# A change to a kernel

A Trainium2 kernel in raw Bass. Each change is traced through the code before it is run; then its result is given, and at the end why.

## The inputs

From the reference program:

~~~python
D_MODEL = 1024
BATCH = 1
SEQ = 512
DEPTH = 1
DEC_BATCH = 8
DEC_SEQ = 1
PAST_LEN = 2048
PAGE_SIZE = 128
N_META = 16
M_HEADS = 4
M_DK = D_MODEL // (2 * M_HEADS)
M_DV = D_MODEL // (2 * M_HEADS)
M_WIDTH = M_HEADS * M_DV
M_CHUNK = 64
A_HD = 64
A_HEADS = D_MODEL // (2 * A_HD)
A_KV_HEADS = 2
A_GROUP = A_HEADS // A_KV_HEADS
A_WIDTH = A_HEADS * A_HD
WINDOW = 128
A_BLOCK = 128
MIX_WIDTH = M_WIDTH + A_WIDTH
REL_BUCKETS = 32
REL_MAX_DIST = 128
N_EXPERTS = 32
TOP_K = 4
D_FF = D_MODEL
SWIGLU_LIMIT = 7.0
SWIGLU_ALPHA = 1.702
MOE_BLOCK = 256
DN_ALPHA = (2.0 * DEPTH) ** 0.25
DN_BETA = (8.0 * DEPTH) ** -0.25
LN_EPS = 1e-5
IN_WIDTHS = (M_HEADS * M_DK, M_HEADS * M_DK, M_WIDTH, M_WIDTH, M_HEADS, M_HEADS,
             A_WIDTH, A_KV_HEADS * A_HD, A_KV_HEADS * A_HD)
N_IN = sum(IN_WIDTHS)
F32 = jnp.float32
kernel_name = 'hymba_mlstm_swa_moe_decode_step'
~~~

The reference program's inputs, by name, type and shape:

~~~text
x_prompt: float32 [1, 512, 1024]
x_sample: float32 [8, 1, 1024]
cache_swa_k: float32 [1, 8, 128, 2, 64]
cache_swa_v: float32 [1, 8, 128, 2, 64]
state_mlstm_C: float32 [1, 8, 4, 128, 128]
state_mlstm_n: float32 [1, 8, 4, 128]
state_mlstm_m: float32 [1, 8, 4]
meta_tokens: float32 [16, 1024]
rel_bias: float32 [32, 8]
w_in: float32 [1, 1024, 2824]
b_igate: float32 [1, 4]
b_fgate: float32 [1, 4]
attn_sinks: float32 [1, 8]
g_mlstm_out: float32 [1, 512]
g_attn_out: float32 [1, 512]
w_out: float32 [1, 1024, 1024]
ln1_g: float32 [1, 1024]
ln1_b: float32 [1, 1024]
w_router: float32 [1, 1024, 32]
b_router: float32 [1, 32]
w_moe1: float32 [1, 32, 1024, 2048]
b_moe1: float32 [1, 32, 2048]
w_moe2: float32 [1, 32, 1024, 1024]
b_moe2: float32 [1, 32, 1024]
ln2_g: float32 [1, 1024]
ln2_b: float32 [1, 1024]
~~~

## The kernel

This version passes the check below. Parts that the changes do not touch are left out, as marked.

~~~python
from contextlib import ExitStack
import numpy as np
import concourse.bass as bass
from concourse import mybir
ALU = mybir.AluOpType
ACT = mybir.ActivationFunctionType
F32 = mybir.dt.float32
I32 = mybir.dt.int32
U32 = mybir.dt.uint32
AX = mybir.AxisListType.X
P = 128
D = 1024
KT = D // P
SEQ, NS, NM = 512, 8, 16
NT = SEQ // P
META = 32
SM = META + NM
COLS = SEQ + SM
H, DV = 4, 128
HA, G, HD = 8, 4, 64
# ... lines 21 to 38 left out
ALPHA = 2.0 ** 0.25
EPS = 1e-5
TILES = (NT, 0, 1, 2, 3)
# ... lines 42 to 46 left out
CH = 256
# ... lines 48 to 53 left out
HALF = COLS // 2
# ... lines 55 to 57 left out
def small(tt):
    return tt == NT
# ... lines 60 to 69 left out
    for tt in range(NT + 1):
# ... lines 71 to 91 left out
UNIT_BANK = [u % BANKS_A if u < EARLY_UNITS else 6 + (u - EARLY_UNITS) % 2 for u in range(len(PLAN))]
# ... lines 93 to 104 left out
        return max(unit_index(kind, c, tt) for tt in range(NT + 1)) + 1
# ... lines 106 to 108 left out
def unit_index(*key):
    return [u[:3] for u in PLAN].index(key)
# ... lines 111 to 115 left out
    use = sum(g < len(XBUF[b]) and XBUF[b][g] == XBUF[a % ROUND][g] for b in range(a % ROUND + 1))
# ... lines 117 to 120 left out
    use = sum(g < GROUPS[i] for i in range(a)) if a >= 0 else -(g < GROUPS[a])
    return j * (16 * YUSE[g]) + 16 * (PRIME + use)
class Chain:
    def __init__(self, eng, sem):
        self.eng, self.sem, self.count, self.base, self.start, self.per_round = eng, sem, {}, {}, {}, {}
    def __call__(self, ins, sem=None, wait=True):
        s = self.sem if sem is None else sem
# ... lines 128 to 143 left out
def decoder_layer(nc, x_prompt, x_sample, cache_k, cache_v, st_C, st_n, st_m, meta, rel_bias, w_in, b_ig, b_fg,
# ... lines 145 to 157 left out
    with ctx:
        def sb(name, n, dt=F32):
            return ctx.enter_context(nc.sbuf_tensor(name, [P, n], dt))
        def sem(name):
            return ctx.enter_context(nc.semaphore(name))
        ring = ctx.enter_context(nc.sbuf_tensor("ring", [P, RING, 2048], F32))
        X = ctx.enter_context(nc.sbuf_tensor("X", [P, NT + 1, D], F32))
        mix = ctx.enter_context(nc.sbuf_tensor("mix", [P, NT + 1, D], F32))
        xT_t = sb("xT", KT * COLS)
        qmT = ctx.enter_context(nc.sbuf_tensor("qmT", [P, H, COLS], F32))
        kmT = ctx.enter_context(nc.sbuf_tensor("kmT", [P, H, COLS], F32))
        kn = ctx.enter_context(nc.sbuf_tensor("kn", [P, NT + 1, 512], F32))
        vaug = ctx.enter_context(nc.sbuf_tensor("vaug", [P, NT + 1, H * (DV + 1)], F32))
        kva = ctx.enter_context(nc.sbuf_tensor("kva", [P, NT + 1, CH], F32))
        kaT = sb("kaT", COLS)
        cst = ctx.enter_context(nc.sbuf_tensor("cst", [P, 4, P], F32))
        ident, strict, causal, ones = (cst[:, i, :] for i in range(4))
# ... lines 175 to 177 left out
        def sml(n, rows=P):
            a = small_at[0]
            small_at[0] += n
            assert small_at[0] <= 1280
            return sm_t[0:rows, a:a + n]
        def chunk(s):
            return ring[:, s, :].rearrange("p (k n) -> p k n", k=KT)
        def rowpair(s):
            return slot(s).rearrange("p (k n) -> p k n", k=2)
        def slot(s):
# ... lines 188 to 191 left out
            return X[:, 2 * (s - RING - 2):2 * (s - RING - 2) + 2, :].rearrange("p t n -> p (t n)")
        xT = xT_t[:, :].rearrange("p (k n) -> p k n", k=KT)
# ... lines 194 to 202 left out
        wgp = ring[:, 10, 1584:1584 + 288].rearrange("p (k n) -> p k n", k=KT)
        wgs = ring[:, 10, 1872:1936].rearrange("p (k n) -> p k n", k=KT)
        ra, rb, rc = (ring[0:4, 11, COLS * i:COLS * (i + 1)] for i in range(3))
        WV, CT, NUM = (ring[:, 11, 516 * i:516 * (i + 1)].rearrange("p (h c) -> p h c", h=H) for i in range(3))
        Ssb = ring[:, 11, :].rearrange("p (h n) -> p h n", h=HA)
        Pm = mix[:, 0:NT, 512:1024].rearrange("p n (h t) -> p h n t", h=H)
        PTa = xT_t[:, 0:2048].rearrange("p (k q) -> p k q", q=P)
# ... lines 210 to 220 stand in the diff
        blank = knf[0:32, 3 * RELW + HA:3 * RELW + HA + 4 * LISTG].rearrange("p (g w) -> p g w", w=4)
        b1q, b1b = knf[:, 0:512], knf[:, 512:1024]
        mf = mix[:, :, :].rearrange("p t n -> p (t n)")
        xg = [mf[:, 256 * i:256 * i + 256] for i in range(6)]
        xgT = [mf[:, 1536 + 256 * i:1792 + 256 * i] for i in range(6)]
        aT = [mf[:, 3072 + 256 * i:3328 + 256 * i] for i in range(2)]
        ysb = [mf[32 * i:32 * i + 32, 3584:4608] for i in range(4)]
        ht = mf[:, 4608:5120]
        qf = qmT[:, :, :].rearrange("p h n -> p (h n)")
        gt, sg = qf[:, 0:256], qf[:, 256:512]
        lt = [qf[:, 512 + 256 * i:768 + 256 * i] for i in range(2)]
        vf = vaug[:, :, :].rearrange("p t n -> p (t n)")
# ... lines 233 to 244 left out
        x1T = vf[:, 1472:2496].rearrange("p (k n) -> p k n", k=KT)
        times128 = vf[0:1, 1456:1460]
        cmpq, cmpo = (knf[0:1, 1024 + OVER * E * i:1024 + OVER * E * (i + 1)].rearrange("p (r e) -> p r e", e=E) for i in range(2))
        b2sb = kva[:, :, :].rearrange("p t n -> p (t n)")[0:E, 0:1024]
        GTT = kaT[0:E, 0:NTOK]
        zb = [ring[:, i // 2, 1024 * (i % 2):1024 * (i % 2) + 1024] for i in range(NT + 1)]
        qaS = sml(4 * NS).rearrange("p (c b) -> p c b", c=4)
        Me = sml(5 * H).rearrange("p (n h) -> p n h", h=H)
        wg = sml(5 * H).rearrange("p (n h) -> p n h", h=H)
        dec = sml(NT * H).rearrange("p (n h) -> p n h", h=H)
        wint = sml(NT * H).rearrange("p (n h) -> p n h", h=H)
        emt = sml(NT * H).rearrange("p (n h) -> p n h", h=H)
# ... lines 257 to 263 stand in the diff
        sinkb = sml(8)
        den4 = sml(8)
        mx8 = sml(8)
        nmx8 = sml(8)
        sum8 = sml(8)
        esk = sml(8)
# ... lines 270 to 275 left out
        NUMS = sml(32).rearrange("p (b h) -> p b h", h=H)
        STs = sml(64)
        PTs = sml(64)
        bSs = sml(128, 64)
        sks = sml(4, 64)
        OTs = sml(64, 64)
# ... lines 282 to 287 stand in the diff
        nbias = sml(1)
        top8 = sml(40).rearrange("p (t k) -> p t k", k=8)
        idx8 = sml(40).rearrange("p (t k) -> p t k", k=8)
        idxf = sml(20).rearrange("p (t k) -> p t k", k=TOPK)
        gat = sml(20).rearrange("p (t k) -> p t k", k=TOPK)
# ... lines 293 to 301 left out
        tabf = knf[0:1, 1024 + 2 * OVER * E:1024 + 2 * OVER * E + 2 * (AHEAD + OVER)].rearrange("p (c j) -> p c j", c=2)
# ... lines 303 to 305 left out
        PS = ctx.enter_context(nc.psum_tensor("PS", [P, 8, 512], F32))
        def bank(i):
            return PS[:, i, :]
        def heads(b0):
            return PS[:, b0:b0 + 2, :].rearrange("p b (h c) -> p (b h) c", c=256)[:, :, 0:DV + 1]
        cst_in, relw_out, band_in, wg_in, gb_in = (sem(n) for n in ("cst_in", "relw_out", "band_in", "wg_in", "gb_in"))
        ch_in, cv_in, cnew_in, bs_in, state_in = (sem(n) for n in ("ch_in", "cv_in", "cnew_in", "bs_in", "state_in"))
        router_in, ln_in, b1_in, b2_in = (sem(n) for n in ("router_in", "ln_in", "b1_in", "b2_in"))
        zeroed, prompt_C_out, ns_done, shift_out, state_out, x1_out = (sem(n) for n in ("zeroed", "prompt_C_out", "ns_done", "shift_out", "state_out", "x1_out"))
        unit_mm, unit_act, unit_dve, dve_chain, act_chain = (sem(n) for n in ("unit_mm", "unit_act", "unit_dve", "dve_chain", "act_chain"))
        pool_chain, rel_mm, rel_done, wg_ready, gate_abs, gate_ln = (sem(n) for n in ("pool_chain", "rel_mm", "rel_done", "wg_ready", "gate_abs", "gate_ln"))
# ... lines 317 to 323 stand in the diff
        rms_pow, rms_scaled, mt_mm, mt_cp, op_mm, ln_stat = (sem(n) for n in ("rms_pow", "rms_scaled", "mt_mm", "mt_cp", "op_mm", "ln_stat"))
        ln_pow, x1_done, x1_mm, x1_cp = (sem(n) for n in ("ln_pow", "x1_done", "x1_mm", "x1_cp"))
        lg_mm, lg_done, iota_done, top_done = (sem(n) for n in ("lg_mm", "lg_done", "iota_done", "top_done"))
        gexp_done, sel_ready, rank_mm, order_ready, extra_ready = (sem(n) for n in ("gexp_done", "sel_ready", "rank_mm", "order_ready", "extra_ready"))
        place_ready, table_set, table_out, idx_ready = (sem(n) for n in ("place_ready", "table_set", "table_out", "idx_ready"))
        count_mm, order_hot, order_mm = (sem(n) for n in ("count_mm", "order_hot", "order_mm"))
        list_in = [sem("list_in0"), sem("list_in1")]
        xt_mm, xt_ready, chunk_used, l1_mm = (sem(n) for n in ("xt_mm", "xt_ready", "chunk_used", "l1_mm"))
        g_ready, sig_ready, a_ready, turn_mm, turn_ready = (sem(n) for n in ("g_ready", "sig_ready", "a_ready", "turn_mm", "turn_ready"))
        l2_mm, y_done, b1_shuf = (sem(n) for n in ("l2_mm", "y_done", "b1_shuf"))
        xg_in = [sem(f"xg_in{i}") for i in range(6)]
        y_out = [sem(f"y_out{i}") for i in range(4)]
        gt_mm, gt_cp, b2_mm, y_ready = (sem(n) for n in ("gt_mm", "gt_cp", "b2_mm", "y_ready"))
        f_done, y_set, f_chain = (sem(n) for n in ("f_done", "y_set", "f_chain"))
        s_abc, s_scaled, gt_ready = sem("s_abc"), sem("s_scaled"), sem("gt_ready")
        steps = sem("steps")
        x_in = [sem(f"x_in{i}") for i in range(NT + 1)]
        slot_in = [sem(f"slot_in{i}") for i in range(SLOTS)]
        fin_out = sem("fin_out")
# ... lines 343 to 348 left out
        def _(sp):
            for tt in range(NT):
                sp.dma_start(X[:, tt, :], xp[:, tt, :]).then_inc(x_in[tt], 16)
            sp.wait_ge(zeroed, 1)
            sp.dma_start(X[0:NS, NT, :], x_sample.rearrange("b o d -> (b o) d")).then_inc(x_in[NT], 16)
            sp.dma_start(X[META:SM, NT, :], meta).then_inc(x_in[NT], 16)
            for s, (kind, col) in enumerate(CHUNKS):
                if s >= STREAM:
                    sp.wait_ge(unit_mm, chunk_units(s - STREAM))
                if kind != "a":
                    sp.dma_start(chunk(s % STREAM), w_in_v[:, :, col:col + CH]).then_inc(slot_in[s % STREAM], 16)
                else:
                    first = 2 * (s - 7)
                    for m in range(2):
                        for kv in range(2):
                            a = col + HD * (first + m + G * kv)
                            sp.dma_start(chunk(s % STREAM)[:, :, P * m + HD * kv:P * m + HD * kv + HD],
                                         w_in_v[:, :, a:a + HD]).then_inc(slot_in[s % STREAM], 16)
            for i in range(4):
                s = len(CHUNKS) + i
                sp.wait_ge(unit_mm, chunk_units(s - STREAM))
# ... lines 370 to 380 left out
            for c in range(2):
                sp.wait_ge(unit_mm, chunk_units(9 + c))
                load_chunk(0, c, W1[c])
            sp.wait_ge(at_out, 2 * NT)
            sp.wait_ge(s_att, 1)
            sp.wait_ge(state_out, 16 * 7)
            sp.wait_ge(prompt_C_out, 32)
# ... lines 388 to 393 stand in the diff
                load_chunk(0, c, W1[c])
            def load_list(e, a, m, first=None):
                n = GROUPS[a]
                src = table[bass.ds(e, 1), :, 0:n, :] if first is None else table[bass.ds(e, 1), :, bass.ds(first, n), :]
                sp.dma_start(raw[a].rearrange("p g w -> p (g w)"),
                             src.rearrange("e i g w -> e i (g w)").to_broadcast([4, 32, 4 * n])).then_inc(list_in[m % 2], 16)
# ... lines 400 to 491 left out
            for tt in range(NT + 1):
                r = NS if small(tt) else P
                sp.dma_start(zb[tt][0:r, :], y_dram[P * tt:P * tt + r, :]).then_inc(x_in[tt], 16)
            for tt in range(NT + 1):
                sp.wait_ge(f_done, tt + 1)
                if small(tt):
# ... lines 498 to 502 left out
        def _(pool):
# ... lines 504 to 509 left out
            dma(table.rearrange("e i g w -> i e (g w)"),
                blank.rearrange("p g w -> p (g w)").unsqueeze(1).to_broadcast([32, E, 4 * LISTG])).then_inc(table_set, 16)
            dma(rel_c, rel_consts).then_inc(rel_in, 16)
            dma(relt, rel_bias).then_inc(rel_in, 16)
            with nc.allow_non_contiguous_dma(reason="a few small columns"):
# ... lines 515 to 517 left out
                dma(gcol[:, 0:4], g_m.rearrange("o (c p) -> p (o c)", p=P)).then_inc(gb_in, 16)
                dma(gcol[:, 4:8], g_a.rearrange("o (c p) -> p (o c)", p=P)).then_inc(gb_in, 16)
                dma(sinkb, bass.AP(sinks.tensor, 0, [[0, P], [1, HA]])).then_inc(gb_in, 16)
                for kv in range(2):
                    for b in range(NS):
                        r0 = 32 * kv + G * b
                        dma(sks[r0:r0 + G, 0:1], bass.AP(sinks.tensor, G * kv, [[1, G], [1, 1]])).then_inc(gb_in, 16)
# ... lines 525 to 535 left out
            pool.wait_ge(unit_dve, emptied(unit_index("kv", 0, NT) + 1, "dve"))
            for b in range(NS):
                dma(cK[P - 1:P, b, :], kva[b:b + 1, NT, 0:P]).then_inc(cnew_in, 16)
                dma(cV[P - 1:P, b, :], kva[b:b + 1, NT, P:2 * P]).then_inc(cnew_in, 16)
            dma(ks_out[0, :, P - 1].rearrange("b h d -> b (h d)"), kva[0:NS, NT, 0:P]).then_inc(state_out, 16)
            dma(vs_out[0, :, P - 1].rearrange("b h d -> b (h d)"), kva[0:NS, NT, P:2 * P]).then_inc(state_out, 16)
            dma(kp_out[0, 0].rearrange("k h d -> k (h d)"), kva[:, NT - 1, 0:P]).then_inc(state_out, 16)
            dma(vp_out[0, 0].rearrange("k h d -> k (h d)"), kva[:, NT - 1, P:2 * P]).then_inc(state_out, 16)
# ... lines 544 to 546 left out
            for kv in range(2):
                for b in range(NS):
                    r0 = 32 * kv + G * b
                    dma(bSs[r0:r0 + G, :], band_dram[G * kv:G * kv + G, P - 1, P:2 * P]).then_inc(bs_in, 16)
# ... lines 551 to 554 left out
            for b in range(NS):
                Cb = Cst[:, H * b:H * b + H, :]
                nc.gpsimd.tensor_tensor(Cb, Cb, abc[:, b, :].unsqueeze(2).to_broadcast([P, H, DV]),
                                        ALU.mult).then_inc(s_scaled, 1)
            pool.wait_ge(unit_mm, max(chunk_units(c) for c in range(len(CHUNKS))))
# ... lines 560 to 566 left out
            pool.wait_ge(s_hdone, 1)
            dma(ns_out.rearrange("o b h d -> (o b) (h d)"), nsb).then_inc(ns_done, 16)
            dma(Cs_out.rearrange("o b h v d -> v (o b h) d"), Cst).then_inc(state_out, 16)
            dma(lng, bass.AP(ln1_g.tensor, 0, [[0, P], [1, D]])).then_inc(ln_in, 16)
            dma(lnb, bass.AP(ln1_b.tensor, 0, [[0, P], [1, D]])).then_inc(ln_in, 16)
            link(nc.gpsimd.memset(powc, -0.5), wait=False)
# ... lines 573 to 583 stand in the diff
                if i:
                    pool.wait_ge(x1_done, i)
                link(nc.gpsimd.tensor_scalar(rstd[0:r], bag[0:r, 1:2], 1.0, EPS, ALU.mult, ALU.add))
                nc.gpsimd.tensor_tensor(rstd[0:r], rstd[0:r], powc[0:r, 0:1], ALU.pow).then_inc(ln_pow, 1)
            def keep_rows(i):
                tt = TILES[i]
                r = NS if small(tt) else P
                pool.wait_ge(x1_done, i + 1)
                dma(x1_dram[P * tt:P * tt + r, :], X[0:r, tt, :]).then_inc(x1_out, 16)
            def list_tokens(i):
                tt = TILES[i]
                r = NS if small(tt) else P
                pool.wait_ge(place_ready, i + 1)
                for k in range(TOPK):
# ... lines 598 to 605 stand in the diff
                if i >= 2:
                    list_tokens(i - 2)
                keep_rows(i)
            list_tokens(NT - 1)
            list_tokens(NT)
            dma(lng, bass.AP(ln2_g.tensor, 0, [[0, P], [1, D]])).then_inc(ln_in, 16)
# ... lines 612 to 651 left out
            for tt in range(NT + 1):
                r = NS if small(tt) else P
# ... lines 654 to 656 left out
                o = rs2[0:r, tt % 2, 0:1]
                link(nc.gpsimd.tensor_scalar(o, bag[0:r, 2 * (tt % 2) + 1:2 * (tt % 2) + 2], 1.0, EPS, ALU.mult, ALU.add))
                nc.gpsimd.tensor_tensor(o, o, powc[0:r, 0:1], ALU.pow).then_inc(ln_pow, 1)
        @block.scalar
        def _(act):
            link = Chain(act, act_chain)
            def empty(kind, a, b):
                u = unit_index(kind, a, b)
# ... lines 665 to 667 left out
                act.wait_ge(unit_mm, u + 1)
# ... lines 669 to 673 left out
                elif kind == "o":
                    r = rows_of(b)
                    ins = nc.scalar.activation(mix[0:r, b, CH * (a - O0):CH * (a - O0) + CH], src[0:r, 0:CH], ACT.Sigmoid)
                elif kind == "v":
                    r = rows_of(b)
                    h0 = 2 * (a - 1)
                    ins = nc.scalar.copy(vaug[0:r, b, :].rearrange("p (h c) -> p h c", h=H)[:, h0:h0 + 2, 0:DV],
                                         src[0:r, 0:CH].rearrange("p (h c) -> p h c", h=2))
                elif kind == "k":
                    ins = nc.scalar.mul(kmT[:, a - K0, 0:HALF], src[:, 0:HALF], float(DV) ** -0.5)
                elif kind == "q":
                    ins = nc.scalar.copy(qmT[:, a - Q0, 0:HALF], src[:, 0:HALF])
# ... lines 686 to 694 left out
            def empty_until(first, *key):
                last = unit_index(*key)
# ... lines 697 to 721 left out
            nc.scalar.activation(SEx, SEx, ACT.Exp, bias=sks[:, 1:2], accum_out=sks[:, 2:3])
            nc.scalar.activation(sks[:, 3:4], sks[:, 0:1], ACT.Exp, bias=sks[:, 1:2]).then_inc(s_aexp, 1)
            def exp_scores(i):
                hs = slice(4 * (i % 2), 4 * (i % 2) + 4)
                act.wait_ge(at_max, i + 1)
                for h in range(4 * (i % 2), 4 * (i % 2) + 4):
                    nc.scalar.activation(Ssb[:, h, :], Ssb[:, h, :], ACT.Exp, bias=nmx8[:, h:h + 1],
                                         accum_out=sum8[:, h:h + 1])
                nc.scalar.activation(esk[:, hs], esk[:, hs], ACT.Exp).then_inc(at_exp, 1)
            def turned_weights(i):
                act.wait_ge(at_tr, i + 1)
                if i >= 2:
                    act.wait_ge(at_pv, i - 1)
                kk = 8 * (i % 2)
                v = PS[:, 4 + 2 * (i % 2):6 + 2 * (i % 2), :].rearrange("p b (k q) -> p (b k) q", q=P)
                if i < 2:
                    nc.scalar.copy(PTa[0:SM, kk:kk + 8:2, :], v[0:SM, 0::2, :])
# ... lines 739 to 770 stand in the diff
                    ins.then_inc(sproj_cp, 1)
            for i in range(NT + 1):
                tt = TILES[i]
                r = NS if small(tt) else P
                act.wait_ge(top_done, i + 1)
                nc.scalar.activation(gat[0:r, tt, :], top8[0:r, tt, 0:TOPK], ACT.Exp, bias=ntop[0:r, tt:tt + 1],
                                     accum_out=gsum[0:r, tt:tt + 1]).then_inc(gexp_done, 1)
# ... lines 778 to 790 left out
            def weighted(group, a, g, free):
                act.wait_ge(l2_mm, group + (g + 1))
                act.wait_ge(y_out[g], free)
                for t in range(4):
                    ins = nc.scalar.mul(ysb[g][:, 256 * t:256 * t + 256], bank(BANK0[a] + g)[32 * t:32 * t + 32, 0:256],
# ... lines 796 to 811 left out
            for tt in range(NT + 1):
                r = NS if small(tt) else P
                act.wait_ge(y_ready, tt + 1)
                act.dma_start(y_dram[P * tt:P * tt + r, :], X[0:r, tt, :]).then_inc(y_set, 16)
# ... lines 816 to 834 left out
        def _(pe):
            mm, tr = nc.tensor.matmul, nc.tensor.transpose
            def emptied_unit(*key):
                u = unit_index(*key)
                who = PLAN[u][3]
                pe.wait_ge(unit_act if who == "act" else unit_dve, emptied(u + 1, who))
            def unit(kind, a, b):
                u = unit_index(kind, a, b)
                dst = bank(UNIT_BANK[u])
# ... lines 844 to 846 left out
                if kind == "x":
                    if b == 0:
                        pe.wait_ge(x_in[a], 32 if small(a) else 16)
                    r = rows_of(a)
                    for k in range(4):
                        ins = tr(dst[:, P * k:P * k + r], X[0:r, a, P * (4 * b + k):P * (4 * b + k) + P], ident[0:r, 0:r])
                elif kind in ("o", "kv", "v"):
# ... lines 854 to 858 left out
                    for k in range(KT):
                        ins = mm(dst[0:rows_of(b), 0:CH], xT[:, k, cols_of(b)], chunk(a % STREAM)[:, k, :],
# ... lines 861 to 937 left out
                elif kind == "nt":
                    pe.wait_ge(s_num, NS)
                    for h in range(H):
                        ins = tr(dst[0:NS, DV * h:DV * h + DV], NUMS[:, :, h], ident)
                elif kind == "sot":
                    emptied_unit("so", 0, 0)
                    for h in range(HA):
                        o = 32 * (h // G) + h % G
                        ins = tr(dst[0:NS, HD * h:HD * h + HD], OTs[:, o:o + 29:G], ident[0:HD, 0:HD])
                ins.then_inc(unit_mm, 1)
            def units_until(first, *key):
                last = unit_index(*key)
# ... lines 950 to 954 left out
            pe.wait_ge(rel_in, 32)
            mm(bank(7)[0:HA, 0:RELW], relt, rel_c[:, 0:RELW], start=True, stop=True).then_inc(rel_mm, 1)
# ... lines 957 to 961 left out
            def new_state(n, k_rows, wv):
                pe.wait_ge(wv_ready, n)
                for h in range(H):
                    ins = mm(heads(4)[:, h, :], k_rows[:, DV * h:DV * h + DV], wv[:, h, :], start=True, stop=True)
                ins.then_inc(state_mm, 1)
            def prompt_chunk(n):
# ... lines 968 to 971 left out
                for h in range(H):
                    mm(heads(0)[:, h, :], qmT[:, h, P * n:P * n + P], CT[:, h, :], start=True, stop=True)
                for h in range(H):
                    ins = mm(heads(2)[:, h, :], Pm[:, h, n, :], vaug[:, n, :].rearrange("p (h c) -> p h c", h=H)[:, h, :],
# ... lines 976 to 978 left out
            def sample_outer(b):
                pe.wait_ge(chunk_read, b // 2 + 1)
                pe.wait_ge(s_vm, b + 1)
                for h in range(H):
                    mm(bank(b % 2)[:, DV * h:DV * h + DV], vms[b % 2][:, DV * h:DV * h + DV], kn[0:NS, NT, DV * h:DV * h + DV],
                       start=True, stop=True)
                mm(bank(2 + b % 2), ident[0:NS, b:b + 1].to_broadcast([NS, P]), qs, start=True, stop=True).then_inc(s_outer, 1)
# ... lines 986 to 1007 left out
            for h in range(H):
                tr(bank(0)[:, DV * h:DV * h + DV], CT[:, h, 0:DV], ident)
            tr(bank(1)[0:H, 0:P], CT[:, :, DV], ident).then_inc(fin_mm, 1)
# ... lines 1011 to 1014 left out
            pe.wait_ge(s_att, 1)
            def scores(i):
                n, half = i // 2, i % 2
                if i >= 2:
                    pe.wait_ge(at_max, i - 1)
                for h in range(4 * half, 4 * half + 4):
                    c, pr = h % G, slice(HD * (h // G), HD * (h // G) + HD)
                    dst = bank(h // 2)[:, 256 * (h % 2):256 * (h % 2) + 256]
                    q = qaT[pr, c, P * n:P * n + P]
                    if n == 0:
                        mm(dst[:, 0:SM], q, kaT[pr, SEQ:COLS], start=True, stop=True)
                        ins = mm(dst[:, P:2 * P], q, kaT[pr, 0:P], start=True, stop=True)
                    else:
                        ins = mm(dst, q, kaT[pr, P * (n - 1):P * (n + 1)], start=True, stop=True)
# ... lines 1029 to 1064 stand in the diff
                pe.wait_ge(rms_scaled, i + 1)
                if i:
# ... lines 1067 to 1079 stand in the diff
                    for k in range(KT):
# ... lines 1081 to 1092 stand in the diff
            def turn_x1(i):
                tt = TILES[i]
                r = NS if small(tt) else P
                pe.wait_ge(x1_done, i + 1)
                if 0 < i < NT:
                    pe.wait_ge(lg_done, i)
                    pe.wait_ge(place_ready, i)
                for k in range(KT):
                    ins = tr(bank((6 if i < NT else 0) + k // 4)[:, P * (k % 4):P * (k % 4) + r], X[0:r, tt, P * k:P * k + P], ident[0:r, 0:r])
                ins.then_inc(x1_mm, 1)
            def logits(i):
                r = NS if small(TILES[i]) else P
# ... lines 1105 to 1109 left out
                for k in range(KT):
                    ins = mm(bank(6)[0:r, 0:E], x1T[:, k, 0:r], wr[:, k, :], start=(k == 0), stop=(k == KT - 1))
                ins.then_inc(lg_mm, 1)
            def rank_tokens(i):
                r = NS if small(TILES[i]) else P
                pe.wait_ge(sel_ready, i + 1)
                pe.wait_ge(x1_cp, i + 1)
                if i:
                    pe.wait_ge(place_ready, i)
                    mm(bank(7)[0:r, 0:E], ones[:, 0:r], SUM[:, i - 1, :], start=True, stop=False)
                mm(bank(7)[0:r, 0:E], strict[:, 0:r], SEL[:, i, :], start=(i == 0), stop=True).then_inc(rank_mm, 1)
# ... lines 1121 to 1136 left out
            mm(bank(2)[0:E, 0:E], ones[:, 0:E], SUM[:, NT, :], start=True, stop=True)
            mm(bank(2)[0:E, E:E + 1], SUM[:, NT, :], ones[:, 0:1], start=True, stop=True).then_inc(count_mm, 1)
            pe.wait_ge(gt_ready, 1)
            for tt in range(NT + 1):
                ins = tr(bank(4 + tt // 4)[0:E, P * (tt % 4):P * (tt % 4) + P], GT_[:, tt, :], ident)
            ins.then_inc(gt_mm, 1)
            pe.wait_ge(order_hot, 1)
            mm(bank(3)[0:1, 0:E], tokid[0:E, 0:1], hot, start=True, stop=True).then_inc(order_mm, 1)
            mm(bank(3)[0:1, E:2 * E], rankc, ident[0:E, 0:E], start=True, stop=True).then_inc(order_mm, 1)
            pe.wait_ge(gt_cp, 1)
            pe.wait_ge(b2_in, 16)
            for tt in range(NT + 1):
                r = NS if small(tt) else P
                if tt >= 2:
                    pe.wait_ge(y_ready, tt - 1)
                for half in range(2):
                    ins = mm(bank(4 * (tt % 2) + half)[0:r, :], GTT[:, P * tt:P * tt + r], b2sb[:, 512 * half:512 * half + 512],
                             start=True, stop=True)
                ins.then_inc(b2_mm, 1)
            def turn_tokens(count, a, landed):
                pe.wait_ge(idx_ready, count + 1)
                for g in range(GROUPS[a]):
                    i = XBUF[a][g]
                    pe.wait_ge(xg_in[i], landed[g])
                    for u in range(2):
                        o = 256 * (g % 2) + P * u
                        ins = tr(bank(6 + g // 2)[:, o:o + P], xg[i][:, P * u:P * u + P], ident)
                    if g % 2 == 1 or g == GROUPS[a] - 1:
                        ins.then_inc(xt_mm, 1)
            def first_product(a, k, s, arrived):
                pe.wait_ge(slot_in[s], arrived)
                for g in range(GROUPS[a]):
                    for t in range(4):
                        ins = mm(bank(BANK0[a] + g)[32 * t:32 * t + 32, :],
                                 xgT[XBUF[a][g]][:, P * (k % 2) + 32 * (k // 2):P * (k % 2) + 32 * (k // 2) + 32],
                                 slot(s)[:, 512 * t:512 * t + 512], start=(k == 0), stop=(k == KT - 1))
                    if k == KT - 1:
                        ins.then_inc(l1_mm, 1)
                if k < KT - 1:
# ... lines 1176 to 1246 left out
        def _(dve):
            V = nc.vector
            link = Chain(dve, dve_chain)
            V.memset(X[0:64, NT, :], 0.0).then_inc(zeroed, 1)
# ... lines 1251 to 1261 left out
            def empty(kind, a, b):
                u = unit_index(kind, a, b)
                dve.wait_ge(unit_mm, u + 1)
# ... lines 1265 to 1275 left out
                elif kind == "g":
                    cs = slice(HALF * b, HALF * b + HALF)
# ... lines 1278 to 1391 left out
            def own_value(b):
                link(V.tensor_scalar(h8(vms[b % 2]), vh[0:NS, NT, :, 0:DV], ident[0:NS, b:b + 1], None, ALU.mult), s_vm)
# ... lines 1394 to 1402 left out
            def prompt_chunk(n):
# ... lines 1404 to 1410 left out
                d4 = den4[:, 0:4]
# ... lines 1412 to 1414 left out
                dve.wait_ge(unit_act, emptied(unit_index("o", O0 + 1, n) + 1, "act"))
                mh = mix[:, n, 0:512].rearrange("p (h c) -> p h c", h=H)
# ... lines 1417 to 1451 left out
            dve.wait_ge(unit_act, emptied(unit_index("o", O0 + 1, NT) + 1, "act"))
            u = empty_until(u, "nt", 0, 0)
            link(V.tensor_tensor(msr, msr, cols4(sden, 0, NS, DV), ALU.mult), s_hdone)
            u = empty_until(u, "sot", 0, 0)
            dve.wait_ge(prompt_C_out, 32)
            dve.sem_inc(s_att, 1)
            dve.wait_ge(band_in, 16)
            S4 = PS[:, 0:4, :].rearrange("p b (h k) -> p (b h) k", h=2)
            def score_maxima(i):
                n, half = i // 2, i % 2
                hs = slice(4 * half, 4 * half + 4)
                Sh, Bh, Qh = Ssb[:, hs], band[:, hs], S4[:, hs]
# ... lines 1464 to 1466 left out
                if n == 0:
                    link(V.memset(Sh[:, :, 0:P], NEG))
                    link(V.scalar_tensor_tensor(Sh[:, :, META:SM], Qh[:, :, META:SM], HD ** -0.5, Bh[:, :, P - NM:P],
                                                ALU.mult, ALU.add))
                    link(V.scalar_tensor_tensor(Sh[:, :, P:2 * P], Qh[:, :, P:2 * P], HD ** -0.5, Bh[:, :, P:2 * P],
                                                ALU.mult, ALU.add))
                else:
                    link(V.scalar_tensor_tensor(Sh, Qh, HD ** -0.5, Bh, ALU.mult, ALU.add))
                link(V.tensor_reduce(mx8[:, hs], Sh, AX, ALU.max))
                link(V.tensor_tensor(mx8[:, hs], mx8[:, hs], sinkb[:, hs], ALU.max))
                link(V.tensor_scalar(nmx8[:, hs], mx8[:, hs], -1.0, None, ALU.mult))
                link(V.tensor_tensor(esk[:, hs], sinkb[:, hs], mx8[:, hs], ALU.subtract), at_max)
            def denominators(i):
                hs = slice(4 * (i % 2), 4 * (i % 2) + 4)
# ... lines 1481 to 1504 stand in the diff
            link(V.tensor_scalar(vals[:, :, :, 0], tokid.unsqueeze(2).to_broadcast([P, NT + 1, TOPK]), 4.0, None, ALU.mult))
            link(V.tensor_copy(vals[:, :, :, 1], tokid.unsqueeze(2).to_broadcast([P, NT + 1, TOPK])))
            link(V.tensor_scalar(keyr0, iota[0:E, :], -1.0, None, ALU.mult))
            link(V.tensor_scalar(keyr0[:, 0:1], keyr0[:, 0:1], 1e5, None, ALU.add))
            link(V.tensor_scalar(keyc0, tokid[0:E, 0:1], -1.0, None, ALU.mult))
            link(V.tensor_scalar(keyc0[0:1], keyc0[0:1], 1e5, None, ALU.add))
            def residual_half(i, half):
# ... lines 1512 to 1518 stand in the diff
                dve.wait_ge(sproj_cp, 1)
                link(V.scalar_tensor_tensor(z, z, ALPHA, sproj, ALU.mult, ALU.add))
                for half in range(2):
                    link(V.bn_stats(bst[0:NS, 6 * half:6 * half + 6], z[:, 512 * half:512 * half + 512]))
            def centre(i):
                r = NS if small(TILES[i]) else P
                link(V.bn_aggr(bag[0:r, 0:2], bst[0:r, :]), ln_stat)
            def normalise(i):
                tt = TILES[i]
                r = NS if small(tt) else P
                z = X[0:r, tt, :]
# ... lines 1530 to 1535 left out
            def turned_x1(i):
                r = NS if small(TILES[i]) else P
                b0 = 6 if i < NT else 0
                dve.wait_ge(x1_mm, i + 1)
                link(V.tensor_copy(x1T[:, :, 0:r], PS[:, b0:b0 + 2, :].rearrange("p b (k n) -> p (b k) n", n=P)[:, :, 0:r]), x1_cp)
            def choose(i):
                tt = TILES[i]
                r = NS if small(tt) else P
# ... lines 1544 to 1551 left out
                link(V.tensor_tensor(OH[i % 2][0:r], iota[0:r, :].unsqueeze(1).to_broadcast([r, TOPK, E]),
                                     idxf[0:r, tt, :].unsqueeze(2).to_broadcast([r, TOPK, E]), ALU.is_equal))
# ... lines 1554 to 1558 left out
            def give_places(i):
                tt = TILES[i]
                r = NS if small(tt) else P
                dve.wait_ge(gexp_done, i + 1)
                link(V.reciprocal(gsum[0:r, tt:tt + 1], gsum[0:r, tt:tt + 1]))
                link(V.tensor_tensor(vals[0:r, tt, :, 2], gat[0:r, tt, :], gsum[0:r, tt:tt + 1].to_broadcast([r, TOPK]), ALU.mult))
                dve.wait_ge(rank_mm, i + 1)
                link(V.tensor_tensor(OR[0:r], OH[i % 2][0:r], bank(7)[0:r, 0:E].unsqueeze(1).to_broadcast([r, TOPK, E]), ALU.mult))
# ... lines 1567 to 1572 left out
            def gates_by_expert(i, done=None):
                tt = TILES[i]
                r = NS if small(tt) else P
                link(V.tensor_tensor(OG[0:r], OH[i % 2][0:r], vals[0:r, tt, :, 2].unsqueeze(2).to_broadcast([r, TOPK, E]), ALU.mult))
                link(V.tensor_reduce(GT_[0:r, tt, :], OG[0:r].rearrange("p k e -> p e k"), AX, ALU.add), done)
# ... lines 1578 to 1709 left out
            def row_statistics(tt):
                r = NS if small(tt) else P
                dve.wait_ge(x_in[tt], 48 if small(tt) else 32)
# ... lines 1713 to 1727 left out
def constants():
# ... lines 1729 to 1734 left out
    half = E // 2
# ... lines 1736 to 1763 left out
~~~

## The check

Each version is built for the chip and then run in the instruction-level simulator with its race detector on. The run must end, and the outputs must be finite and agree with the reference within bounds. A version can fail by a data race, a semaphore race, a deadlock, NaN or inf, wrong values, a read of memory that it has not written, or a refusal by the build. The simulator fills memory that was never written with NaN and refuses most reads of bytes that still belong to an earlier tile. The race detector takes semaphore waits and drains, with what follows from them, as order. Queue order serves between TensorE's matmuls and transposes, except in the row-tile case below; on another engine it does not order a compute instruction's write after an earlier compute instruction's read, whatever the distance. It also counts as data races, when nothing orders them, two engines on one PSUM bank and 32-partition quadrant, reads included; two matmuls from different row tiles of one tiling mode into one bank and quadrant; and two Pool instructions in which different Q7 cores both read or both write the same 16 partitions, the cores being counted from each operand's start partition. A wait on an engine's compute instruction covers its earlier compute instructions. Most reads of SBUF or PSUM bytes last written under another tensor's name are refused, padding included.

## Change 1, to the kernel above

~~~diff
--- before.py
+++ after.py
@@ -210,11 +210,16 @@
         band = xT_t[:, 2048:4096].rearrange("p (h n) -> p h n", h=HA)
         wr = xT_t[:, 4096:4352].rearrange("p (k n) -> p k n", k=KT)
         br = xT_t[:, 4352:4384]
-        mixT = [qmT[:, :, :].rearrange("p h n -> p (h n)")[:, 1024 * i:1024 * (i + 1)].rearrange("p (k n) -> p k n", k=KT)
+        mixT = [qmT[:, :, :].rearrange("p h n -> p (h n)")[:, 512 * i:512 * (i + 1)].rearrange("p (k n) -> p k n", n=P)
                 for i in range(2)]
+        mixTs = qmT[:, :, :].rearrange("p h n -> p (h n)")[:, 2048:2048 + KT * NS].rearrange("p (k n) -> p k n", k=KT)
+        scaled_id = [qmT[:, :, :].rearrange("p h n -> p (h n)")[:, 1024 + 512 * i:1536 + 512 * i].rearrange("p (h q) -> p h q", h=4)
+                     for i in range(2)]
         lng = kmT[:, :, :].rearrange("p h n -> p (h n)")[:, 0:1024]
         lnb = kmT[:, :, :].rearrange("p h n -> p (h n)")[:, 1024:2048]
         knf = kn[:, :, :].rearrange("p t n -> p (t n)")
+        attT = [mix[:, n, 512:1024].rearrange("p (c q) -> p c q", c=4) for n in range(NT)]
+        sqT = [knf[:, 512 * n:512 * n + 512].rearrange("p (c q) -> p c q", c=4) for n in range(NT)]
         rel_c = knf[0:E, 0:2 * RELW]
         relx = knf[0:HA, 2 * RELW:3 * RELW]
         relt = knf[0:E, 3 * RELW:3 * RELW + HA]
@@ -257,7 +262,7 @@
         big_b = sml(1)
         bf_b = sml(1)
         SEx = ring[0:64, 11, 1548:1676]
-        xsq = knf[:, 512:1024]
+        xsq = vaug[:, :, :].rearrange("p t n -> p (t n)")[:, 1472:1984]
         sproj = knf[0:NS, 1536:2560]
         nsb = mix[0:NS, NT, 512:1024]
         gcol = sml(8)
@@ -282,6 +287,8 @@
         ss2 = sml(2 * (NT + 1)).rearrange("p (t g) -> p t g", g=2)
         rs2 = sml(2 * (NT + 1)).rearrange("p (t g) -> p t g", g=2)
         powc = sml(4)
+        var2 = sml(2 * NT).rearrange("p (t g) -> p t g", g=2)
+        ratio = sml(NT)
         bst = sml(12)
         bag = sml(4)
         rstd = sml(1)
@@ -317,7 +324,7 @@
         gate_rows, col_gates, exp_gates, exp_intra, wv_ready, state_mm = (sem(n) for n in ("gate_rows", "col_gates", "exp_gates", "exp_intra", "wv_ready", "state_mm"))
         out_mm, state_ready, chunk_read, fin_mm, fin_copied, s_gates = (sem(n) for n in ("out_mm", "state_ready", "chunk_read", "fin_mm", "fin_copied", "s_gates"))
         s_exp, s_sel, s_vm, s_outer, s_num = (sem(n) for n in ("s_exp", "s_sel", "s_vm", "s_outer", "s_num"))
-        s_hdone, sproj_cp, rel_in = (sem(n) for n in ("s_hdone", "sproj_cp", "rel_in"))
+        s_hdone, sproj_cp, rel_in, at_den, at_sq, ss_mm, ss_in, x_scaled = (sem(n) for n in ("s_hdone", "sproj_cp", "rel_in", "at_den", "at_sq", "ss_mm", "ss_in", "x_scaled"))
         s_max, s_aexp, s_pn = (sem(n) for n in ("s_max", "s_aexp", "s_pn"))
         s_att, at_mm, at_max = (sem(n) for n in ("s_att", "at_mm", "at_max"))
         at_exp, at_tr, at_pt, at_pv, at_out, sq_done = (sem(n) for n in ("at_exp", "at_tr", "at_pt", "at_pv", "at_out", "sq_done"))
@@ -388,6 +395,7 @@
             sp.dma_start(b2sb, b2.rearrange("o e n -> (o e) n")).then_inc(b2_in, 16)
             for c in range(6, 12):
                 load_chunk(0, c, (W1 + W2[0])[c])
+            sp.wait_ge(op_mm, 1)
             load_bias(0)
             sp.wait_ge(op_mm, 1 + 2 * NT)
             for c in range(2, 6):
@@ -573,11 +581,21 @@
             nc.gpsimd.iota(iota, [[1, E]], base=0, channel_multiplier=0, allow_small_or_imprecise_dtypes=True)
             nc.gpsimd.iota(tokid, [[P, NT + 1]], base=0, channel_multiplier=1,
                            allow_small_or_imprecise_dtypes=True).then_inc(iota_done, 1)
-            def rms_power(tt):
-                r = NS if small(tt) else P
-                pool.wait_ge(sq_done, TILES.index(tt) + 1)
-                link(nc.gpsimd.tensor_scalar(rs2[0:r, tt, :], ss2[0:r, tt, :], 1.0 / 512, EPS, ALU.mult, ALU.add))
-                nc.gpsimd.tensor_tensor(rs2[0:r, tt, :], rs2[0:r, tt, :], powc[0:r, 0:2], ALU.pow).then_inc(rms_pow, 1)
+            pool.wait_ge(unit_mm, max(unit_index("x", tt, 1) for tt in range(NT)) + 1)
+            for tt in range(NT):
+                nc.gpsimd.tensor_scalar(X[:, tt, :], X[:, tt, :], ALPHA, None, ALU.mult).then_inc(x_scaled, 1)
+            def rms_small():
+                pool.wait_ge(sq_done, 1)
+                link(nc.gpsimd.tensor_scalar(rs2[0:NS, NT, :], ss2[0:NS, NT, :], 1.0 / 512, EPS, ALU.mult, ALU.add))
+                nc.gpsimd.tensor_tensor(rs2[0:NS, NT, :], rs2[0:NS, NT, :], powc[0:NS, 0:2], ALU.pow).then_inc(rms_pow, 1)
+            def rms_ratios(part, t0, t1):
+                pool.wait_ge(sq_done, 2)
+                pool.wait_ge(ss_in, part + 1)
+                v, r = var2[:, t0:t1, :], rs2[:, t0:t1, :]
+                link(nc.gpsimd.tensor_scalar(v, ss2[:, t0:t1, :], 1.0 / 512, EPS, ALU.mult, ALU.add))
+                link(nc.gpsimd.tensor_tensor(r, v, powc[:, 0:1].unsqueeze(1).to_broadcast([P, t1 - t0, 2]), ALU.pow))
+                link(nc.gpsimd.tensor_tensor(ratio[:, t0:t1], v[:, :, 1], r[:, :, 1], ALU.mult))
+                nc.gpsimd.tensor_tensor(ratio[:, t0:t1], ratio[:, t0:t1], r[:, :, 0], ALU.mult).then_inc(rms_pow, 1)
             def norm_power(i):
                 r = NS if small(TILES[i]) else P
                 pool.wait_ge(ln_stat, i + 1)
@@ -598,8 +616,9 @@
                     nc.gpsimd.indirect_dma_start(out=table_rows, out_offset=bass.IndirectOffsetOnAxis(
                         ap=place[0:r, tt, k:k + 1].bitcast(U32), axis=0), in_=vals[0:r, tt, k, :], in_offset=None,
                         bounds_check=E * 32 * LISTG - 1, oob_is_err=False).then_inc(table_out, 16)
-            for tt in TILES:
-                rms_power(tt)
+            rms_small()
+            rms_ratios(0, 0, NT - 1)
+            rms_ratios(1, NT - 1, NT)
             pool.wait_ge(table_set, 16)
             for i in range(NT + 1):
                 norm_power(i)
@@ -739,32 +758,36 @@
                     nc.scalar.copy(PTa[:, kk + 1:kk + 8:2, :], v[:, 1::2, :]).then_inc(at_pt, 1)
                 else:
                     nc.scalar.copy(PTa[:, kk:kk + 8, :], v).then_inc(at_pt, 1)
+            def squares(i):
+                act.wait_ge(at_pv, i + 1)
+                nc.scalar.activation(sqT[i // 2][:, 2 * (i % 2):2 * (i % 2) + 2, :],
+                                     bank(4 + 2 * (i % 2))[:, 0:256].rearrange("p (c q) -> p c q", c=2), ACT.Square).then_inc(at_sq, 1)
+            def group_squares(r, tt, g, done=None):
+                link(nc.scalar.activation(xsq[0:r, :], mix[0:r, tt, 512 * g:512 * g + 512], ACT.Square,
+                                          accum_out=ss2[0:r, tt, g:g + 1]), done)
+            def scale_rows(tt):
+                act.wait_ge(rms_pow, 2 if tt < NT - 1 else 3)
+                nc.scalar.mul(mix[:, tt, 0:512], mix[:, tt, 0:512], ratio[:, tt:tt + 1]).then_inc(rms_scaled, 1)
+            act.wait_ge(s_att, 1)
+            group_squares(NS, NT, 0)
+            group_squares(NS, NT, 1, sq_done)
             exp_scores(0)
+            for tt in range(NT):
+                group_squares(P, tt, 0, sq_done if tt == NT - 1 else None)
+            act.wait_ge(rms_pow, 1)
+            for g in range(2):
+                ins = nc.scalar.mul(mix[0:NS, NT, 512 * g:512 * g + 512], mix[0:NS, NT, 512 * g:512 * g + 512], rs2[0:NS, NT, g:g + 1])
+            ins.then_inc(rms_scaled, 1)
             for i in range(2 * NT):
                 if i + 1 < 2 * NT:
                     exp_scores(i + 1)
+                if i:
+                    squares(i - 1)
                 turned_weights(i)
-            act.wait_ge(at_out, 2 * NT)
-            act.wait_ge(s_att, 1)
-            def squares(tt):
-                r = NS if small(tt) else P
-                for g in range(2):
-                    ins = nc.scalar.activation(xsq[0:r, :], mix[0:r, tt, 512 * g:512 * g + 512], ACT.Square,
-                                               accum_out=ss2[0:r, tt, g:g + 1])
-                    link(ins) if g == 0 else link(ins, sq_done)
-            def scale_groups(tt):
-                r = NS if small(tt) else P
-                act.wait_ge(rms_pow, TILES.index(tt) + 1)
-                nc.scalar.mul(mix[0:r, tt, 0:512], mix[0:r, tt, 0:512], rs2[0:r, tt, 0:1])
-                nc.scalar.mul(mix[0:r, tt, 512:1024], mix[0:r, tt, 512:1024], rs2[0:r, tt, 1:2]).then_inc(rms_scaled, 1)
-            squares(TILES[0])
-            squares(TILES[1])
-            scale_groups(TILES[0])
-            scale_groups(TILES[1])
-            for i in range(2, NT + 1):
-                squares(TILES[i])
-                scale_groups(TILES[i])
-                if i == 2:
+            squares(2 * NT - 1)
+            for tt in range(NT):
+                scale_rows(tt)
+                if tt == 1:
                     act.wait_ge(op_mm, 1)
                     for t in range(4):
                         ins = nc.scalar.copy(sproj[:, 256 * t:256 * t + 256], bank(2)[32 * t:32 * t + NS, 0:256])
@@ -1029,36 +1052,51 @@
                 ins.then_inc(at_mm, 1)
             def turn_weights(i):
                 n, half = i // 2, i % 2
-                pe.wait_ge(at_exp, i + 1)
+                pe.wait_ge(at_den, i + 1)
                 if i >= 2:
                     pe.wait_ge(at_out, i - 1)
+                    pe.wait_ge(at_sq, i - 1)
                 for h in range(4 * half, 4 * half + 4):
                     for kb in range(2):
                         m = 2 * h + kb
                         w = SM if n == 0 and kb == 0 else P
-                        ins = tr(bank(4 + m // 4)[0:w, P * (m % 4):P * (m % 4) + P], Ssb[:, h, P * kb:P * kb + w], ident)
+                        ins = mm(bank(4 + m // 4)[0:w, P * (m % 4):P * (m % 4) + P], Ssb[:, h, P * kb:P * kb + w],
+                                 scaled_id[half][:, h % 4, :], start=True, stop=True)
                 ins.then_inc(at_tr, 1)
             def weighted_values(i):
                 n, half = i // 2, i % 2
                 pe.wait_ge(at_pt, i + 1)
                 k0 = SM if n == 0 else P
-                for h in range(4 * half, 4 * half + 4):
-                    v = slice(P + HD * (h // G), P + HD * (h // G) + HD)
-                    prev = kva[0:k0, NT if n == 0 else n - 1, v]
-                    dst = bank(4 + 2 * half)[:, HD * (h % 4):HD * (h % 4) + HD]
-                    mm(dst, PTa[0:k0, 2 * h, :], prev, start=True, stop=False)
-                    ins = mm(dst, PTa[:, 2 * h + 1, :], kva[:, n, v], start=False, stop=True)
+                v = slice(P + HD * half, P + HD * half + HD)
+                prev = kva[0:k0, NT if n == 0 else n - 1, v]
+                for odd in range(2):
+                    dst = bank(4 + 2 * half)[HD * odd:HD * odd + HD, 0:256]
+                    m = 8 * half + 2 * odd
+                    mm(dst, prev, PTa[0:k0, m:m + 5:4, :], start=True, stop=False)
+                    ins = mm(dst, kva[:, n, v], PTa[:, m + 1:m + 6:4, :], start=False, stop=True)
                 ins.then_inc(at_pv, 1)
+            def sum_squares(n):
+                if n == 0:
+                    pe.wait_ge(at_max, 2 * NT)
+                pe.wait_ge(at_sq, 2 * n + 2)
+                for c in range(4):
+                    ins = mm(bank(3)[:, n:n + 1], sqT[n][:, c, :], ones[:, 0:1], start=(c == 0), stop=(c == 3))
+                if n >= NT - 2:
+                    ins.then_inc(ss_mm, 1)
             scores(0)
             scores(1)
             turn_weights(0)
             scores(2)
             for i in range(2 * NT):
+                if i == 2 * NT - 1:
+                    for n in range(NT - 1):
+                        sum_squares(n)
                 weighted_values(i)
                 if i + 1 < 2 * NT:
                     turn_weights(i + 1)
                 if i + 3 < 2 * NT:
                     scores(i + 3)
+            sum_squares(NT - 1)
             def turn_rows(i):
                 tt = TILES[i]
                 r = NS if small(tt) else P
@@ -1067,13 +1105,15 @@
                     pe.wait_ge(mt_cp, i)
                 else:
                     pe.wait_ge(at_out, 2 * NT)
-                for k in range(KT):
+                for k in range(KT if small(tt) else 4):
                     ins = tr(bank(k // 4)[:, P * (k % 4):P * (k % 4) + r], mix[0:r, tt, P * k:P * k + P], ident[0:r, 0:r])
                 ins.then_inc(mt_mm, 1)
             def project(i, half):
                 s0 = len(CHUNKS)
                 if half == 0:
                     pe.wait_ge(mt_cp, i + 1)
+                    if i == 2:
+                        pe.wait_ge(ss_in, 2)
                     if i >= 2:
                         pe.wait_ge(ln_stat, i - 1)
                 if small(TILES[i]):
@@ -1081,12 +1121,12 @@
                         if k % 2 == 0:
                             pe.wait_ge(slot_in[(s0 + k // 2) % STREAM], streamed(s0 + k // 2))
                         for t in range(4):
-                            ins = mm(bank(2)[32 * t:32 * t + NS, 0:256], mixT[i % 2][:, k, 0:NS],
+                            ins = mm(bank(2)[32 * t:32 * t + NS, 0:256], mixTs[:, k, :],
                                      rowpair((s0 + k // 2) % STREAM)[:, k % 2, 256 * t:256 * t + 256],
                                      start=(k == 0), stop=(k == KT - 1))
                 else:
                     for k in range(KT):
-                        ins = mm(bank(2 + 2 * (i % 2) + half), mixT[i % 2][:, k, :],
+                        ins = mm(bank(2 + 2 * (i % 2) + half), mixT[i % 2][:, k, :] if k < 4 else attT[TILES[i]][:, k - 4, :],
                                  rowpair((s0 + k // 2) % STREAM)[:, k % 2, 512 * half:512 * half + 512],
                                  start=(k == 0), stop=(k == KT - 1))
                 ins.then_inc(op_mm, 1)
@@ -1481,24 +1521,35 @@
                 dve.wait_ge(at_exp, i + 1)
                 link(V.tensor_tensor(den4[:, hs], sum8[:, hs], esk[:, hs], ALU.add))
                 link(V.reciprocal(den4[:, hs], den4[:, hs]))
+                link(V.tensor_tensor(scaled_id[i % 2], ident.unsqueeze(1).to_broadcast([P, 4, P]),
+                                     den4[:, hs].unsqueeze(2).to_broadcast([P, 4, P]), ALU.mult), at_den)
             def attended(i):
                 n, half = i // 2, i % 2
                 dve.wait_ge(at_pv, i + 1)
-                link(V.tensor_tensor(mix[:, n, 512 + 256 * half:768 + 256 * half].rearrange("p (h c) -> p h c", h=4),
-                                     bank(4 + 2 * half)[:, 0:256].rearrange("p (h c) -> p h c", h=4),
-                                     den4[:, 4 * half:4 * half + 4].unsqueeze(2).to_broadcast([P, 4, HD]), ALU.mult), at_out)
+                cs = slice(2 * half, 2 * half + 2)
+                link(V.tensor_tensor(attT[n][:, cs, :], bank(4 + 2 * half)[:, 0:256].rearrange("p (c q) -> p c q", c=2),
+                                     gcol[:, 4 + 2 * half:6 + 2 * half].unsqueeze(2).to_broadcast([P, 2, P]), ALU.mult), at_out)
+            def group_sums(part, t0, t1):
+                dve.wait_ge(ss_mm, part + 1)
+                link(V.tensor_copy(ss2[:, t0:t1, 1], bank(3)[:, t0:t1]), ss_in)
             score_maxima(0)
             score_maxima(1)
             for i in range(2 * NT):
                 denominators(i)
                 if i + 2 < 2 * NT:
                     score_maxima(i + 2)
+                if i == 2 * NT - 1:
+                    group_sums(0, 0, NT - 1)
                 attended(i)
+            group_sums(1, NT - 1, NT)
             def turned_rows(i):
-                r = NS if small(TILES[i]) else P
                 dve.wait_ge(mt_mm, i + 1)
-                link(V.tensor_tensor(mixT[i % 2][:, :, 0:r], PS[:, 0:2, :].rearrange("p b (k n) -> p (b k) n", n=P)[:, :, 0:r],
-                                     gcol.unsqueeze(2).to_broadcast([P, KT, r]), ALU.mult), mt_cp)
+                if small(TILES[i]):
+                    link(V.tensor_tensor(mixTs, PS[:, 0:2, :].rearrange("p b (k n) -> p (b k) n", n=P)[:, :, 0:NS],
+                                         gcol.unsqueeze(2).to_broadcast([P, KT, NS]), ALU.mult), mt_cp)
+                else:
+                    link(V.tensor_tensor(mixT[i % 2], bank(0).rearrange("p (k n) -> p k n", n=P),
+                                         gcol[:, 0:4].unsqueeze(2).to_broadcast([P, 4, P]), ALU.mult), mt_cp)
             dve.wait_ge(iota_done, 1)
             for zero in (SEL, GT_, vals):
                 link(V.memset(zero, 0.0))
@@ -1512,7 +1563,8 @@
                 tt = TILES[i]
                 z = X[:, tt, 512 * half:512 * half + 512]
                 dve.wait_ge(op_mm, 2 * i + half)
-                link(V.scalar_tensor_tensor(z, z, ALPHA, bank(2 + 2 * (i % 2) + half), ALU.mult, ALU.add))
+                dve.wait_ge(x_scaled, tt + 1)
+                link(V.scalar_tensor_tensor(z, bank(2 + 2 * (i % 2) + half), rs2[:, tt, 1:2], z, ALU.mult, ALU.add))
                 link(V.bn_stats(bst[:, 6 * half:6 * half + 6], z))
             def residual_small():
                 z = X[0:NS, NT, :]
~~~

### Trace

1. The diff, in order.
   - Views: `mixT` shrinks to 512 columns each in qmT; `mixTs`, `scaled_id`, `attT` (mix columns 512:1024) and `sqT` (knf 0:2048) are new.
   - `xsq` moves to vaug 1472:1984; `var2` and `ratio` take 12 more small columns.
   - Semaphores `at_den, at_sq, ss_mm, ss_in, x_scaled` are added.
   - SP waits `op_mm` 1 before `load_bias(0)`.
   - Pool scales X by ALPHA and splits the rms work into `rms_small` and `rms_ratios`.
   - ACT gets `squares(i)` on banks 4 and 6, `group_squares` and `scale_rows`.
   - PE normalises through `scaled_id`, writes attention transposed in banks 4 and 6, and adds `sum_squares` in bank 3.
   - PE turns four blocks per full tile and reads `attT` in `project`.
   - DVE builds `scaled_id`, writes `attT`, copies the sums and changes the residual.

2. Views and indices. The `mixT` slots are 0:512 and 512:1024, `scaled_id` is 1024:1536 and 1536:2048, and `mixTs` is 2048:2112, so they are disjoint. qmT has 4*560 = 2240 columns, so all fit. The small total cannot be formed from the printed lines; growth is 8 + 4 columns.

3. Does the transposed product keep the head order? For half 1, odd 1, m = 10. `PTa[..., m:m+5:4, :]` takes blocks 10 and 14, the kb=0 blocks of heads 5 and 7; `m+1:m+6:4` takes 11 and 15. The output has partitions 64:128 and 256 columns. Head h = 4*half + 2*j + odd puts channel 64h + d at block 2*half + j, partition 64*odd + d. `attT[n][:, cs, :]` with cs = 2:4 and gain `gcol[:, 6:8]` match that. Each output stays within a 2 KiB bank. The odd=1 start clears bits in quadrants 2 and 3 only, by the Trainium skill's PSUM page, so the odd=0 sum stands.

4. Is the normalisation right? The matmul gives `Ssb.T @ diag(1/den)`, with output [w, 128], so column q is scaled by 1/den of q. `scaled_id` comes from `denominators`, and `turn_weights(i)` waits `at_den` i+1. Its reuse at i+2 follows `attended(i)`, which waited on `at_pv`; the earlier PE reads precede that in queue. For rms, ratio = v1*r1*r0 with r1 = v1^-0.5, which is r0/r1. The residual multiplies the bank by r1, giving r0*m + r1*a. The algebra holds, and the small tile keeps both scales.

5. Can the attention loop deadlock? For i=0, `weighted_values(0)` needs `at_pt` 1 from `turned_weights(0)`. For i=1, `turn_weights(2)` needs `at_out` 1, `at_sq` 1 and `at_den` 3. ACT has queued `exp_scores(2)` and `squares(0)` before `turned_weights(1)`, and both need only earlier work. At i=7, `sum_squares(2)` needs `at_sq` 6, given by `squares(5)` in ACT trip 6. `ss_mm` reaches 1 at n=2 and 2 at n=3, matching `group_sums(0, ...)` and `group_sums(1, ...)`. `rms_small` needs `sq_done` 1, raised before any later attention wait. No cycle shows.

6. Who uses banks 4 and 6 after the product? DVE in `attended(i)`: `dve.wait_ge(at_pv, i + 1)`, then it reads `bank(4 + 2 * half)[:, 0:256]`. ACT in `squares(i)`: `act.wait_ge(at_pv, i + 1)`, then it reads `bank(4 + 2 * (i % 2))[:, 0:256]`. Both read the same bank on all four quadrants, released by the same increment. Can something else separate them?

7. First trip, i=0, bank 4. ACT order is `exp_scores(0)`, group squares, the small scaling, `exp_scores(1)`, `turned_weights(0)`, `exp_scores(2)`, `squares(0)`. `exp_scores(2)` waits `at_max` 3, raised by `score_maxima(2)`, which DVE issues before `attended(0)`. So ACT's last DVE-derived wait lies before `attended(0)`. The first ACT wait that follows it is `at_tr` 2 in `turned_weights(1)`, through `at_den` 2, and that comes after `squares(0)`. In the other direction, DVE before `attended(0)` waits `at_exp` 1, the `score_maxima(2)` waits, and `at_pv` 1. None waits `at_sq`. Lines 1464 to 1466 inside `score_maxima` are left out, but they come before `at_max` 3, on which `exp_scores(2)` and so `squares(0)` depend, so they cannot wait on `squares(0)` without a cycle.

8. Middle trip, i=3, bank 6. `squares(3)` follows `exp_scores(5)`, which waits `at_max` 6; `score_maxima(5)` is in DVE trip 3, before `attended(3)`. Both then wait `at_pv` 4. The pair is unordered as before. Last trip, i=7: `squares(7)` waits `at_pv` 8. `attended(7)` follows `group_sums(0)`, whose `ss_mm` 1 rests on `at_sq` 6 only, and then waits `at_pv` 8. Unordered too.

9. Does it matter that both are reads? The Trainium skill's PSUM page says a ScalarE read with a VectorE read on one bank and 32-partition quadrant collides, same bytes or not. The check counts reads as well. PE's later waits on both `at_out` and `at_sq` order the next write behind both readers, but not the readers with each other.

10. Remaining places. `sproj` overlaps `sqT[3]` at 1536:2048: its copy waits `op_mm` 1, and `project` is queued after `sum_squares(NT - 1)` on PE, so it closes. `load_bias(0)` is held by the same count if its lines write `b1q`. Bank 3 is free for `sum_squares` after `at_max` 8, and `project(2, ...)` waits `ss_in` 2. Pool's X scaling waits for the x transposes, and the residual waits `x_scaled`. Pool operands are all SBUF. The shapes of the ACT and DVE operands agree, and each has at most one PSUM tensor input.

11. Weighing. The build shows no refusal, and the numbers come out right on paper. The ACT and DVE reads of banks 4 and 6 are released by one `at_pv` value with no path between them, on all eight trips. The race detector is expected to report a PSUM bank conflict at `squares(0)` against `attended(0)`.

Verdict before the run: it fails with a data race (chance of passing: 7 in 100).

### Result

The version failed with a data race.

~~~text
PsumBankConflict: PSUM bank conflict (core 0): DVE READ(PS) and the earlier Activation READ(PS) both use PSUM bank 4, partitions 0-31, and nothing orders them: the earlier instruction is Activation instruction #92 and engine DVE is only synchronized with Activation instructions through #86.
Prior Instruction I-4543 : ACT Activation wait:S[at_pv]>=1 out=[dt.float32@kn_set:[[2560, 128], [1, 256]]] in=[dt.float32@PS_set+2048:[[4096, 128], [1, 256]], 0, 1, 0] func=ActivationFunctionType.Square  update:S[at_sq]++1
Current Instruction I-10954 : DVE TensorTensor wait:S[at_pv]>=1 out=[dt.float32@mix_set+512:[[5120, 128], [1, 256]]] in=[dt.float32@PS_set+2048:[[4096, 128], [1, 256]], dt.float32@smalls_set+126:[[1280, 128], [1, 2], [0, 128]]] op=AluOpType.mult  update:S[at_out]++1
~~~

## Trying a fix

Steps 6 and 7 found it: Activation #92 is `squares(0)`, the DVE TensorTensor `attended(0)`, both on bank 4 after `at_pv` 1. ACT should wait `at_out`: that also puts `sum_squares(3)` behind the bank 3 read in `group_sums(0)`, which step 10 missed; a DVE `at_sq` wait would not.

~~~diff
--- before.py
+++ after.py
@@ -761,4 +761,5 @@
             def squares(i):
                 act.wait_ge(at_pv, i + 1)
+                act.wait_ge(at_out, i + 1)
                 nc.scalar.activation(sqT[i // 2][:, 2 * (i % 2):2 * (i % 2) + 2, :],
                                      bank(4 + 2 * (i % 2))[:, 0:256].rearrange("p (c q) -> p c q", c=2), ACT.Square).then_inc(at_sq, 1)
~~~

Each `squares(i)` now follows `attended(i)`, which needs `at_pv` from `turned_weights(i)` and `at_max` work queued earlier, never `at_sq` i+1, so no cycle appears. At i=7, `group_sums(0)` needs only `squares(5)`. Its read precedes `at_out` 8, hence `at_sq` 8 and the last bank 3 write. The left-out lines and the small-column total remain the risk; the printed orderings weigh towards a pass. Chance of passing: 83 in 100.

The patched version passed the check.

The pass confirms that ACT waiting `at_out` in `squares` ends the bank 4 report without deadlock; no run reported bank 3, and the patched version was not run on a chip. It cures the fault, giving up the overlap of the two reads. The forecast's "`at_pv` from `turned_weights(i)`" is false: PE raises `at_pv` in `weighted_values(i)`, which waits for the `at_pt` of `turned_weights(i)`. Its "needs only `squares(5)`", like step 8's "rests on `at_sq` 6 only", holds among the squares alone: `pe.wait_ge(at_max, 2 * NT)` and `turn_weights(7)` precede `group_sums(0)` too, without a cycle. The small-column total was no longer a risk: the failing version had already been built with it, and the patch adds no column. A `ss_in` 1 wait in `sum_squares(3)` would mend bank 3 separately.

## Why change 1 failed

The deciding rule, in the check text and on the Trainium skill's PSUM page, is that two engines on one bank and 32-partition quadrant must be ordered, reads against reads included. Before the change `attended` was the one printed reader of the product: ACT squared the rows of `mix`, in SBUF, after `at_out` 2 * NT. The same rule holds for a PE write beside a DVE read.

A chip would be harmed too if the two reads overlap: that page measures ScalarE-read against VectorE-read as `PSUM_COLLISION`, with wrong data for the readers.

The trace in hindsight. The forecast in the verdict was right, and by the cause reported; steps 6 and 7 decided it. Step 7's "ACT order is `exp_scores(0)`, group squares" is incomplete: the two `group_squares(NS, NT, ...)` calls precede `exp_scores(0)`, and only the full-tile ones follow it; the finding is untouched. Step 10's "Bank 3 is free for `sum_squares` after `at_max` 8" is false for n=3: in the failing version the path behind `at_sq` 8 reaches DVE through `at_den` 8, before `group_sums(0, 0, NT - 1)` reads the bank. The result settles that no left-out wait separated the first bank 4 pair.

To carry over. When a change adds a second engine reading a PSUM bank in the same 32-partition quadrant, check that the two readers are ordered with each other and not merely both behind the producer. Where a later sum goes to another column of a bank already being read out, check the writer's wait against that read too.
